# A change to a kernel

A Trainium2 kernel in raw Bass. Each change is traced through the code before it is run; then its result is given, and at the end why.

## The inputs

From the reference program:

~~~python
D_MODEL = 1024
BATCH = 1
SEQ = 512
DEPTH = 1
FOURIER_GROUPS = 4
FOURIER_WIDTH = D_MODEL // 2
FOURIER_GROUP_DIM = FOURIER_WIDTH // FOURIER_GROUPS
MLA_HEADS = 8
QK_NOPE_DIM = 64
QK_ROPE_DIM = 32
V_HEAD_DIM = (D_MODEL // 2) // MLA_HEADS
Q_LORA_RANK = 384
KV_LORA_RANK = 256
Q_BLOCK = 128
ROPE_THETA = 10000.0
D_FF = 2816
NORM_EPS = 1e-6
N_ADA = 9
W_IN_COLS = FOURIER_WIDTH + Q_LORA_RANK + KV_LORA_RANK + QK_ROPE_DIM + 2 * D_MODEL
SPLIT_1 = FOURIER_WIDTH
SPLIT_2 = SPLIT_1 + Q_LORA_RANK
SPLIT_3 = SPLIT_2 + KV_LORA_RANK
SPLIT_4 = SPLIT_3 + QK_ROPE_DIM
HEAD_DIM = 64
NSA_HEADS = 8
NSA_KV = 2
DSA_HEADS = 8
IDX_HEADS = 4
IDX_DIM = 64
CMP_LEN = 32
CMP_STRIDE = 16
CMP_HIDDEN = 2 * HEAD_DIM
SLC_LEN = 64
SLC_TOPN = 16
WIN = 512
DSA_TOPK = 256
D_FF_2 = 4 * D_MODEL
D_MIX = (NSA_HEADS + DSA_HEADS) * HEAD_DIM
EPS = 1e-6
SLC_Q_BLOCK = 16
NEG = -1e30
NSA_COLS = [NSA_HEADS * HEAD_DIM] + [NSA_KV * HEAD_DIM] * 6 + [NSA_HEADS * 3]
D_IN = sum(IN_COLS)
def setup_inputs(seed=0):
    out = dict(first_inputs(seed))
    for name, value in second_inputs(seed + 1).items():
        if name != "x":
            out[name + "_2"] = value
    return out
def setup_inputs(seed=0):
    import zlib
    import numpy as np
    out = dict(_drawn_inputs(seed))
    spreads = {}
    factors = {'ada_b': 4.127,
     'ffn1_norm': 8.0,
     'mix_norm': 8.0,
     'q_norm': 8.0,
     'w_q_up': 8.0,
     'kv_norm': 8.0,
     'w_kv_up': 4.817,
     'w_mla_out': 4.517,
     'ffn2_norm': 8.0,
     'b_ada_2': 3.469,
     'g_pre_mix_2': 4.467,
     'g_post_mix_2': 8.0,
     'g_pre_ffn_2': 8.0,
     'g_post_ffn_2': 8.0,
     'cmp_pe_k_2': 8.0,
     'cmp_pe_v_2': 56.514,
     'cmp_w1_k_2': 3.105,
     'cmp_w2_k_2': 3.165}
    for name, (base, spread) in spreads.items():
        noise = np.random.default_rng([zlib.crc32(name.encode()), seed]).standard_normal(out[name].shape)
        drawn = base * np.exp(spread * noise) if base else spread * noise
        out[name] = __import__('jax').numpy.asarray(drawn.astype(out[name].dtype))
    for name, factor in factors.items():
        out[name] = (out[name] * factor).astype(out[name].dtype)
    return out
~~~

## The kernel

This version passes the check below. Parts that the changes do not touch are left out, as marked.

~~~python
from contextlib import ExitStack
import numpy as np
import concourse.bass as bass
from concourse import mybir
F32 = mybir.dt.float32
F32R = mybir.dt.float32r
I32 = mybir.dt.int32
ALU = mybir.AluOpType
ACT = mybir.ActivationFunctionType
AX = mybir.AxisListType.X
P = 128
D = 1024
T = 512
NC = D // P
NQ = T // P
HT = T // 2
# ... lines 17 to 20 left out
QK = NOPE + ROPE_1
NSA_HEADS, NSA_KV, HD = 8, 2, 64
# ... lines 23 to 30 left out
SLOT = 2048
# ... lines 32 to 34 left out
PT_SLOT = 3 * PT_ROW + 512
# ... lines 36 to 44 left out
FFN_TILES = 2 * sum(ITERS) + 16
W_FFN1 = 0
W_MIX = W_FFN1 + FFN_TILES
# ... lines 48 to 54 left out
W_OUT = W_MLA + 2
W_FFN2 = W_OUT + 4
# ... lines 57 to 67 left out
ADA_START = len(START_STEPS)
# ... lines 69 to 74 left out
V_PE = 256
A_FFN1, A_MIX, A_FFN2, A_PREMIX, A_POSTMIX, A_PREFFN, A_POSTFFN, A_G1, A_G3 = range(0, 72, 8)
X_INIT, X_F1A, X_F1B, X_MIX, X_F2A, X_F2B, X_FINAL, X_ATT, X_END = range(0, 72, 8)
# ... lines 78 to 105 left out
def build(nc, a, out):
    ctx = ExitStack()
    base = -(-nc.sbuf_base // 512) * 512
    used = [base]
    def place(name, shape, dt=F32, at=None):
        n = 4 * int(np.prod(shape[1:]))
        if at is None:
            at = used[0]
            used[0] += -(-n // 32) * 32
        return nc.alloc_sbuf_tensor_at(name, shape, dt, offset=at)
    def sem(name):
        return ctx.enter_context(nc.semaphore(name))
    raw = place("raw", [P, 2, SLOT])
    w_hi = place("w_hi", [P, 2, SLOT], F32R)
    w_lo = place("w_lo", [P, 2, SLOT], F32R)
    xT = place("xT", [P, NC, T])
    h_hi = place("h_hi", [P, NC, T], F32R)
    h_lo = place("h_lo", [P, NC, T], F32R)
    tt = place("tt", [P, 2, T])
    sq = place("sq", [P, 2, T])
    rb = place("rb", [P, T])
    sq_sum = place("sq_sum", [P, T])
    std = place("std", [P, T])
    ones = place("ones", [P, P])
    kst = place("kst", [P, K_COLS])
    vec = place("vec", [P, 320])
    mod = place("mod", [P, 120])
    fac = place("fac", [P, 72])
    cT = place("cT", [P, 2, NC])
    xx = std[:, 2 * P:3 * P]
    warm = place("warm", [P, 1])
    tile_rows = vec[:, 121:122]
    x_sums = std[:, 3 * P:3 * P + NQ]
# ... lines 139 to 144 stand in the diff
    def at(kb):
        assert arena + kb * KB <= end, kb
        return int(arena + kb * KB)
# ... lines 148 to 151 left out
    g_hi = place("g_hi", [P, 16, T], F32R, at=at(0))
    g_lo = place("g_lo", [P, 16, T], F32R, at=at(32))
    sg = place("sg", [P, 2, T], at=at(64))
# ... lines 155 to 160 stand in the diff
    lat = place("lat", [P, 5, T], at=at(36))
    kr_raw = place("kr_raw", [QK, T], at=at(86))
    sq_sum2 = place("sq_sum2", [P, T], at=at(88))
# ... lines 164 to 227 left out
    ps = ctx.enter_context(nc.psum_tensor("ps", [P, 8, 512], F32))
    B_ADA, B_NORM, B_NORM2 = 4, 5, 6
# ... lines 230 to 232 left out
    ROWS_Q = P // NQ
    SCALED_BANKS = {1: (6, 7), 2: (6, 7), 3: (2, 3), 4: (4, 7)}
    def scaled(i, m):
        return ps[:, SCALED_BANKS[i][m % 2]] if i else tt[:, m % 2]
    def norm_bank(i):
        return B_NORM2 if i == 5 else B_NORM
# ... lines 239 to 241 left out
    raw_in = [sem("raw_in0"), sem("raw_in1")]
    hi_done = sem("hi_done")
    split_done = sem("split_done")
    tile_used = sem("tile_used")
# ... lines 246 to 253 left out
    x_ready, y_ready = sem("x_ready"), sem("y_ready")
    n_tr = sem("norm_turned")
    n_sq, n_acc, n_sum, n_std, n_inv, n_rb = (sem(f"norm_{s}") for s in ("sq", "acc", "sum", "std", "inv", "rb"))
    l_sq, l_acc, l_sum, l_std, l_inv, l_rb = (sem(f"lat_{s}") for s in ("sq", "acc", "sum", "std", "inv", "rb"))
    h_t, h_hi_done, h_lo_done = sem("h_t"), sem("h_hi_done"), sem("h_lo_done")
# ... lines 259 to 264 stand in the diff
    q_ev = sem("q_ev")
    win_mm, win_hi, win_free = sem("win_mm"), sem("win_hi"), sem("win_free")
    u_half, u_folded, u_low = sem("u_half"), sem("u_folded"), sem("u_low")
# ... lines 268 to 275 left out
        sem(s) for s in ("gate_mm", "gate_done", "yb_mm", "yb_read", "yb_sum", "yb_hi", "yb_lo"))
# ... lines 277 to 286 left out
    out_tr, out_ev, out_done = sem("out_tr"), sem("out_ev"), sem("out_done")
    wo2_mm = sem("wo2_mm")
    ident = kst[:, K_ID:K_ID + P]
# ... lines 290 to 296 stand in the diff
        return ON_DVE * (i - 1 - (i > N_PREFFN)) + m + 1
    def last_added(i):
        return added(i - 1 if i == N_PREFFN else i, ON_DVE - 1)
# ... lines 300 to 304 left out
    def tile_plan():
# ... lines 306 to 330 left out
        def parts(*names):
            loads, c = [], 0
            for name, n in names:
                first = I2[name] if isinstance(name, str) else I2[name[0]] + name[1]
# ... lines 335 to 352 left out
    arrived = {}
    for n in range(N_TILES):
        loads_before[n % 2] += len(plan[n][0]) if n in plan else 1
        arrived[n] = 16 * loads_before[n % 2]
# ... lines 357 to 368 left out
    def slot(t, n, kc, cols):
        room = t[:, n % 2] if t is raw else split_room(n)[t is w_lo]
        return room[:, 0:kc * cols].rearrange("p (k c) -> p k c", c=cols)
# ... lines 372 to 375 left out
        for iters in ITERS:
# ... lines 377 to 380 left out
    def signal(ins, s, i, per, tiles=1):
        ins.then_inc(tile_used, tiles) if i % per == per - 1 else ins.then_inc(s, 1)
    def wait_product(eng, s, i, per, n0, tiles=1, before=0):
# ... lines 384 to 393 left out
    def wait_rot2(eng, i):
        if ROT2[i][1]:
            eng.wait_ge(tile_used, ROT2[i][0] + 1)
        else:
            eng.wait_ge(rp_mm, 4 + sum(1 - last for _, last in ROT2[:i + 1]))
    @block.sync
    def _(sp):
        sp.dma_start(kst[:, 0:P], a["kst"][:, 0:P]).then_inc(id_in, 16)
        x_rows = a["x"].rearrange("o (c p) d -> p (o c) d", p=P)
        for c in range(NQ):
            sp.dma_start(x_nat[:, c], x_rows[:, c]).then_inc(x_in[c], 16)
# ... lines 405 to 407 left out
        def load_ada(s):
            w, c = ada_rows(s)
            if s < ADA_START + 2:
                sp.wait_ge(row_summed, (1, 4)[s - ADA_START])
            else:
                sp.wait_ge(ada_summed, s - 1 - ROWS)
            sp.dma_start(ada[:, s % 2], w[:, :, c:c + 256]).then_inc(ada_in[s % 2], 16)
# ... lines 415 to 420 stand in the diff
            if not first:
                sp.wait_ge(split_done, n0 + 2 * i + u - 1)
            src = w[:, :, bass.ds((i + it0) * 256, 256)]
            sp.dma_start(slot(raw, n0 + u, NC, 256), src).then_inc(raw_in[(n0 + u) % 2], 16)
        def load_down(n0, w, k0, kc, j, u):
            n = n0 + 2 * j + u
            sp.wait_ge(split_done, n - 1)
            sp.dma_start(slot(raw, n, kc, 256), w[:, k0 + u * kc:k0 + u * kc + kc, 256 * j:256 * j + 256]).then_inc(raw_in[n % 2], 16)
        for i in range(2):
            halves, gate_w, up_w, down_w = ffn_tiles(i)
            for half, (n0, it0, iters) in enumerate(halves):
                i0 = 0
                s0 = (ADA_START, ADA_START + 16, 38, 50)[2 * i + half]
                if n0 == 0:
                    load_gu(0, 0, gate_w, 0, 0, first=True)
                    for q, s in enumerate(START_STEPS):
                        w, c = ada_rows(s)
                        if q == 7:
                            sp.wait_ge(row_summed, 1)
                        sp.dma_start(start_ada(q), w[:, :, c:c + 256]).then_inc(start_in[q], 16)
                        if q == 1:
                            load_gu(0, 0, up_w, 0, 1, first=True)
                    load_gu(0, 1, gate_w, 0, 0)
                    load_ada(s0)
                    load_ada(s0 + 1)
                    sp.dma_start(kst[:, P:K_COLS], a["kst"][:, P:K_COLS]).then_inc(kst_in, 16)
                    load_gu(0, 1, up_w, 0, 1)
# ... lines 448 to 454 stand in the diff
                        s = s0 + u
# ... lines 456 to 461 stand in the diff
                        load_down(n0 + 2 * iters, down_w, 2 * it0, kc, j, u)
                    if i == 0 and j % 2 == 0:
                        for u in range(2):
                            load_ada(s0 + 2 * iters + j + u)
            if i == 0:
                for n in range(W_MIX, W_FFN2):
                    load_tile(n)
            else:
                for n in range(W_IN2, W_FFN3):
                    load_tile(n)
                    if n == W_CMP[0]:
                        for j, name in enumerate(("cmp_w2_k_2", "cmp_w2_k_2", "cmp_w2_v_2")):
                            sp.wait_ge(split_done, n)
                            sp.dma_start(w2sb[:, j, :], a[name].rearrange("o p d -> p (o d)")).then_inc(w2_in, 16)
        up_w, down_w = w2d(a["w_up_2"]), w2d(a["w_down_2"])
        for half in range(2):
            n0 = W_FFN3 + 16 * half
            with sp.Fori(0, 4) as it:
                for u in range(2):
                    sp.wait_ge(split_done, it * 2 + (n0 + u - 1))
                    src = up_w[:, :, bass.ds(it * 512 + (2048 * half + 256 * u), 256)]
                    sp.dma_start(slot(raw, n0 + u, NC, 256), src).then_inc(raw_in[(n0 + u) % 2], 16)
# ... lines 484 to 531 left out
    def turned(t):
        first = PT_SLOT * (2 * (t // 8 % 2) + t % 2)
# ... lines 534 to 541 left out
    def _(pool):
# ... lines 543 to 604 left out
        scaled = [0]
# ... lines 606 to 622 left out
        for half in range(2):
# ... lines 624 to 632 left out
    def _(pe):
# ... lines 634 to 637 left out
        def group(o, n, kc, cols, c0, m, xh, xl, k0=0, start=True, stop=True, middle=None):
            wh, wl = slot(w_hi, n, kc, cols), slot(w_lo, n, kc, cols)
# ... lines 640 to 645 left out
        def pair_of_groups(banks, n, h_ready, first_done=None, high_first=False, middle=None):
            wh, wl = slot(w_hi, n, NC, 256), slot(w_lo, n, NC, 256)
            for k in range(NC):
                if middle is not None and k == NC // 2:
                    middle()
                if high_first:
                    pe.wait_ge(h_hi_done, h_ready + k + 1)
                    for m in range(2):
                        c = slice(P * m, P * m + P)
                        pe.matmul(ps[:, banks[m]], wh[:, k, c], h_hi[:, k], start=k == 0, stop=False)
                        pe.matmul(ps[:, banks[m]], wl[:, k, c], h_hi[:, k], start=False, stop=False)
                pe.wait_ge(h_lo_done, h_ready + k + 1)
                for m in range(2):
                    c = slice(P * m, P * m + P)
                    if high_first:
                        last = pe.matmul(ps[:, banks[m]], wh[:, k, c], h_lo[:, k], start=False, stop=k == NC - 1)
                    else:
                        last = mm3(ps[:, banks[m]], wh[:, k, c], wl[:, k, c], h_hi[:, k], h_lo[:, k], k == 0, k == NC - 1)
                    if first_done is not None and k == NC - 1 and m == 0:
                        last.then_inc(first_done, 1)
            return last
# ... lines 667 to 680 left out
        def norm_sum(i):
            if i:
                pe.wait_ge(n_std, i)
            bank, plain = norm_bank(i), ones[:, 0:ROWS_Q]
            pe.wait_ge(n_acc, last_added(i))
            quarter_sums(bank, sq_sum2 if i == N_FINAL_PRE else sq_sum, plain, True, False)
            for m in range(ON_DVE, NC):
                if m == NC - 1 and i in IDLE_NORMS:
                    idle_products(4, 0)
                pe.wait_ge(n_sq, squared(i, m))
                weight = gain2[:, m:m + 1].broadcast_to([P, ROWS_Q]) if i == N_FINAL_PRE else plain
                last = quarter_sums(bank, sq[:, m % 2], weight, False, m == NC - 1)
            last.then_inc(n_sum, 1)
        def columns_spread(bank):
            for c in range(NQ):
                last = pe.matmul(ps[:, bank, P * c:P * c + P], rb[:, c:c + 1].broadcast_to([P, P]), ident,
                                 start=True, stop=True)
            return last
        def norm_turn(i):
            pe.wait_ge(n_std, i + 1)
            pe.transpose(ps[:, norm_bank(i), P:2 * P], std[:, 0:P], ident).then_inc(n_tr, 1)
        def norm_spread(i):
            if i == N_POSTMIX:
                pe.wait_ge(n_inv, i + 1)
                spread(norm_bank(i), rb[:, 0:P]).then_inc(n_rb, 1)
            else:
                if i in IDLE_NORMS:
                    idle_products(2, 0)
                norm_turn(i)
                if i in IDLE_NORMS:
                    idle_products(2, 0)
                pe.wait_ge(n_inv, i + 1)
                columns_spread(norm_bank(i)).then_inc(n_rb, 1)
                if i in IDLE_NORMS:
                    idle_products(7, 0)
        def final_sum():
            quarter_sums(B_NORM2, sq_sum, ones[:, 0:ROWS_Q], True, False)
            for m in range(ON_DVE, NC):
                last = quarter_sums(B_NORM2, sq[:, m % 2], ones[:, 0:ROWS_Q], False, m == NC - 1)
            last.then_inc(f_sum, 1)
# ... lines 721 to 726 stand in the diff
                pe.wait_ge(ada_rows_ev, i + (s - ADA_START) // 2)
            for q in range(NQ):
                last = pe.matmul(ps[ROWS_Q * q:ROWS_Q * q + ROWS_Q, B_ADA, 0:P], ones[:, 0:ROWS_Q],
                                 ada_sum[:, q // 2, P * (q % 2):P * (q % 2) + P], start=True, stop=True)
            last.then_inc(ada_mm, 2)
        pe.wait_ge(id_in, 16)
        for i in range(2 * NQ):
# ... lines 734 to 736 left out
            if i >= 4:
                pe.wait_ge(x_ready, X_INIT + i - 3)
# ... lines 739 to 748 left out
        def rows_spread():
            pe.wait_ge(n_inv, 1)
            columns_spread(B_NORM).then_inc(n_rb, 1)
# ... lines 752 to 776 left out
        def first_products(u, k):
            wh, wl = slot(w_hi, u, NC, 256), slot(w_lo, u, NC, 256)
# ... lines 779 to 813 left out
        def gate_up(i, half, it):
            f = ffn[i]
            n0, it0, iters = ffn_tiles(i)[0][half]
            x0 = ((X_F1A, X_F1B), (X_F2A, X_F2B))[i][half]
            s0 = (ADA_START, ADA_START + 16, 38, 50)[2 * i + half]
            for u in range(2):
                pe.wait_ge(split_done, it * 2 + (n0 + u + 1))
# ... lines 821 to 827 stand in the diff
            halves = ffn_tiles(i)[0]
            for half, (n0, it0, iters) in enumerate(halves):
                s0 = (ADA_START, ADA_START + 16, 38, 50)[2 * i + half]
                x0 = ((X_F1A, X_F1B), (X_F2A, X_F2B))[i][half]
                first = i == 0 and half == 0
                if first:
                    pe.wait_ge(split_done, 3)
                    pe.wait_ge(f["silu"], 2 + START)
                    pair_of_groups((0, 1), 2, 0).then_inc(tile_used, 1)
                    pe.wait_ge(mod_read, 4)
                    ada_pair(s0)
                    pe.wait_ge(split_done, 4)
                    pe.wait_ge(f["hid"], 2 + START)
                    pair_of_groups((2, 3), 3, 0).then_inc(tile_used, 1)
                    pe.wait_ge(split_done, 5)
                    pe.wait_ge(f["silu"], 4 + START)
                    pair_of_groups((0, 1), 4, 0, middle=lambda: ada_pair(s0 + 2)).then_inc(tile_used, 1)
                    pe.wait_ge(split_done, 6)
# ... lines 846 to 852 stand in the diff
                with pe.Fori(0, 2) as jj:
                    for jo in range(2):
                        pe.wait_ge(x_ready, jj * 4 + (x0 + 2 * jo - 2))
                        for u in range(2):
                            if i == 0 and jo == 1 and u == 1:
                                ada_pair(s0 + 2 * iters, jj)
                            n = n1 + 2 * jo + u
                            pe.wait_ge(split_done, jj * 4 + (n + 1))
                            pe.wait_ge(f["hid"], 2 * it0 + iters * (u + 1) + START)
                            for m in range(2):
                                last = group(ps[:, 2 * jo + m], n, iters, 256, P * m, P, g_hi, g_lo,
                                             k0=iters * u, start=u == 0, stop=u == 1)
                                if u == 1 and m == 0:
# ... lines 866 to 873 stand in the diff
            return group(ps[0:m, g % 4], n, kc, cols, c0, m, xh, xl)
        g = 0
        for j, outs in enumerate((((0, P), (P, P)), ((0, P), (P, P)), ((0, P), (64, QK)), ((0, P), (P, P)), ((0, P), (P, P)))):
# ... lines 877 to 884 stand in the diff
                    for i, (b, s) in enumerate(((B_NORM, sq_sum), (B_NORM2, sq_sum2))):
                        pe.wait_ge(l_acc, (3, 5)[i])
                        quarter_sums(b, s, ones[:, 0:ROWS_Q], True, True).then_inc(l_sum, 1)
                if g == 9:
                    pe.wait_ge(l_inv, 1)
                    spread(B_NORM, rb[:, 2 * P:3 * P])
                    spread(B_NORM2, rb[:, 3 * P:4 * P]).then_inc(l_rb, 1)
                last = win_group(g, n, NC, plan[n][2], c0, m, h_hi, h_lo)
# ... lines 893 to 895 left out
        pe.wait_ge(split_done, n + 1)
        ch, cl = slot(w_hi, n, 1, 256)[:, 0], slot(w_lo, n, 1, 256)[:, 0]
        def along_d(gr):
            pe.wait_ge(win_free, g + gr - 3)
# ... lines 900 to 924 left out
        for j in range(2):
            n = W_FO + j
            pe.wait_ge(split_done, n + 1)
            wh, wl = slot(w_hi, n, 4, 512), slot(w_lo, n, 4, 512)
# ... lines 929 to 1034 left out
        for i in range(8):
            n = W_MLA + i // 4
            if i % 4 == 0:
                pe.wait_ge(split_done, n + 1)
            pe.wait_ge(gate_done, 13 + i) if i < 4 else pe.wait_ge(yb_read, i - 3)
            signal(group(ps[:, i % 4], n, 4, 512, P * (i % 4), P, o_hi, o_lo), yb_mm, i, 4)
        pe.wait_ge(split_done, W_OUT + 1)
        pe.wait_ge(yb_read, 6)
        wh, wl = slot(w_hi, W_OUT, NC, 256), slot(w_lo, W_OUT, NC, 256)
        for k in range(NC):
            pe.wait_ge(yb_lo, k + 1)
            for i in range(2):
                c = slice(P * i, P * i + P)
                last = mm3(ps[:, i], wh[:, k, c], wl[:, k, c], h_hi[:, k], h_lo[:, k], k == 0, k == NC - 1)
                if k == NC - 1:
                    signal(last, wo_mm, i, 2)
        for i in range(2, 8):
            n = W_OUT + i // 2
            if i % 2 == 0:
# ... lines 1054 to 1061 stand in the diff
        norm_spread(N_FINAL_PRE)
        r = [0]
        def proj(n, half, middle=None):
            i = ROT1 + r[0]
            if r[0] == 2:
                pe.wait_ge(n_std, N_FINAL_PRE + 1)
# ... lines 1068 to 1073 left out
        def next_tile(n):
            pe.wait_ge(split_done, n + 1)
# ... lines 1076 to 1078 left out
        signal(pair_of_groups((1, 0), n, 24, rp_mm, high_first=True), rp_mm, 1, 2)
# ... lines 1080 to 1124 left out
        def compress(j):
# ... lines 1126 to 1128 left out
            wh, wl = slot(w_hi, n, 16, P), slot(w_lo, n, 16, P)
# ... lines 1130 to 1236 left out
        plain = ones[:, 0:ROWS_Q]
# ... lines 1238 to 1257 left out
        def four_groups(n, h_ready):
            def products(k, u):
                wh, wl = slot(w_hi, n + u, NC, 256), slot(w_lo, n + u, NC, 256)
# ... lines 1261 to 1279 left out
        for half in range(2):
# ... lines 1281 to 1319 left out
        for m in range(NC):
            pe.wait_ge(x_ready, X_END + m + 1)
# ... lines 1322 to 1333 left out
    def norm_squares(act, i, ready, first, src, chunks=range(NC)):
        for m in chunks:
            act.wait_ge(ready, first + m + 1)
            if m >= 2:
                act.wait_ge(n_acc, added(i, m - 2))
            elif i > 1:
                act.wait_ge(n_acc, last_added(i - 1))
            act.activation(sq[:, m % 2], src[:, m], ACT.Square).then_inc(n_sq, 1)
    def norm_root(act, i):
        act.wait_ge(n_sum, i + 1)
        if i:
# ... lines 1345 to 1353 stand in the diff
        def rows(v, lo, n, r, c=0):
            src = v.rearrange("o (m p) -> (o m) p", p=P) if len(v.shape) == 2 else v.rearrange("(m p) -> m p", p=P)
# ... lines 1356 to 1368 left out
        act.activation(cT[:, 0, :], cT[:, 0, :], ACT.Silu).then_inc(c_ready, 1)
# ... lines 1370 to 1376 left out
        act.activation(std[:, 0:NQ], x_sums, ACT.Sqrt, scale=1.0 / D, bias=eps[:, 0:1]).then_inc(n_std, 1)
# ... lines 1378 to 1383 left out
        def ada_columns(s, i=0):
            act.wait_ge(ada_mm, i * 2 + (s + 2))
            act.wait_ge(mod_in, i * (16 * NQ) + (MOD_START + 8 * NQ * (s - ADA_START)))
            act.copy(ada_rows, ps[:, B_ADA, 0:P]).then_inc(ada_rows_ev, 1)
            act.wait_ge(ada_rows_ev, i + ((s - ADA_START) // 2 + 1))
            for q in range(NQ):
                c = 2 * s + q
                dst = mod[:, c:c + 1] if isinstance(i, int) else mod[:, bass.ds(i * 4 + c, 1)]
                act.dma_start(dst, ada_rows[ROWS_Q * q:ROWS_Q * q + 1, :]).then_inc(mod_in, 16)
        def run_ffn(i):
# ... lines 1394 to 1400 stand in the diff
                        act.activation(sg[:, m], ps[:, m], ACT.Silu).then_inc(f["silu"], 1)
                    ada_columns(s0, it)
                if i == 0 and half == 0:
                    for v in range(2):
                        ada_columns(s0 + 2 * iters + 2 * v)
# ... lines 1406 to 1414 stand in the diff
                root_table(act)
                norm_squares(act, 3, x_ready, X_F2B, xT, chunks=range(4, NC))
# ... lines 1417 to 1419 left out
        for j in range(5):
            act.wait_ge(win_free, j + 1)
            act.wait_ge(l_acc, j - 1) if j >= 2 else act.wait_ge(n_sum, 2)
            act.activation(sq[:, j % 2], lat[:, j], ACT.Square).then_inc(l_sq, 1)
        def fold_high(j):
            wait_product(act, win_mm, 6 + j, 2, W_MIX)
            act.copy(upper_u[:, j % 2], ps[:, (6 + j) % 4, HT:T]).then_inc(u_half, 1)
            act.wait_ge(u_folded, 2 * j + 2)
            act.wait_ge(win_free, 7 + j)
            act.copy(u_hi[:, j], tt[:, j % 2]).then_inc(win_hi, 1)
        def along_d_high(j):
            wait_product(act, win_mm, j, 4, W_DFT_D, before=5)
            act.copy(a_hi[:, j], ps[:, (10 + j) % 4]).then_inc(win_hi, 1)
        def along_s_high(j):
            wait_product(act, win_mm, j, 4, W_DFT_S, before=8)
# ... lines 1435 to 1492 left out
        def exps(t):
# ... lines 1494 to 1496 left out
            act.activation(p1[:, (t + 3) % P1_SLOTS], ps[:, B_S[t % len(B_S)]], ACT.Exp, bias=small1[:, 8 + t % 8:9 + t % 8],
                           scale=QK ** -0.5, accum_out=small1[:, 16 + t % 16:17 + t % 16]).then_inc(at_exp, 1)
# ... lines 1499 to 1510 left out
        act.wait_ge(tile_used, W_QUP + 2)
# ... lines 1512 to 1521 left out
            act.activation(gate[:, i], ps[:, i % 4], ACT.Sigmoid).then_inc(gate_done, 1)
        for i in range(8):
# ... lines 1524 to 1530 stand in the diff
        run_ffn(1)
        norm_root(act, N_FINAL_PRE)
        act.wait_ge(f_sum, 1)
        act.activation(std[:, P:2 * P], ps[:, B_NORM2, 0:P], ACT.Sqrt, scale=1.0 / D, bias=eps[:, 0:1]).then_inc(f_std, 1)
        mod_high(act, 3, 72)
        def raw_copy(i):
# ... lines 1537 to 1540 left out
            for lo in (0, HD):
                first, second = slice(lo, lo + 32), slice(lo + 32, lo + HD)
# ... lines 1543 to 1548 left out
        act.copy(sq_sum[:], ps[:, B_NORM2]).then_inc(f_kept, 1)
# ... lines 1550 to 1574 left out
        def blocks_high(j):
# ... lines 1576 to 1581 left out
            for rows, odd in ((lower, 0), (upper, 1)):
                first = V_PE + 32 * j + odd
# ... lines 1584 to 1650 left out
        for half in range(2):
# ... lines 1652 to 1665 left out
    def _(dve):
        count = [0]
        def step(ins):
            count[0] = count[0] + 1
            ins.then_inc(dve_step, 1)
            dve.wait_ge(dve_step, count[0])
        def column(t, c):
            return t[:, c:c + 1]
# ... lines 1674 to 1683 left out
        def norm_add(i, m):
            dve.wait_ge(n_sq, squared(i, m))
            src = sq[:, m % 2]
            if m == 0:
                if i:
                    dve.wait_ge(n_sum, i)
                if i > 1:
                    dve.wait_ge(n_acc, last_added(i - 1))
                if i == N_FINAL_PRE:
                    step(dve.tensor_scalar(sq_sum2[:], src, column(gain2, 0), None, ALU.mult))
                dve.tensor_copy(sq_sum[:], src).then_inc(n_acc, 1)
            else:
                dve.wait_ge(n_acc, added(i, m - 1))
                if i == N_FINAL_PRE:
                    step(dve.scalar_tensor_tensor(sq_sum2[:], src, column(gain2, m), sq_sum2[:], ALU.mult, ALU.add))
                dve.tensor_tensor(sq_sum[:], sq_sum[:], src, ALU.add).then_inc(n_acc, 1)
        def norm_inverse(i):
            if i == N_POSTMIX:
                dve.wait_ge(n_std, i + 1)
                dve.reciprocal(rb[:, 0:P], std[:, 0:P]).then_inc(n_inv, 1)
            else:
                dve.wait_ge(n_tr, i - (i > N_POSTMIX))
                dve.reciprocal(rb[:, 0:NQ], ps[:, norm_bank(i), P:2 * P:ROWS_Q]).then_inc(n_inv, 1)
        def norm_of(i):
            dve.wait_ge(n_rb, i + 1)
            return ps[:, norm_bank(i)]
        def chunks_then_add(i, chunk):
            for m in range(NC):
# ... lines 1712 to 1717 stand in the diff
                if m is not None:
                    if m >= 2:
                        dve.wait_ge(h_lo_done, 8 * i + m - 1)
                    dve.scalar_tensor_tensor(scaled(i, m), xT[:, m], column(fac, factor + m), inverse,
                                             ALU.mult, ALU.mult).then_inc(h_t, 1)
                if m != chunks[0]:
# ... lines 1724 to 1729 stand in the diff
            step(dve.tensor_scalar(running, w[:, 0], cT[:, c, 0:1], None, ALU.mult))
            for j in range(1, NC):
                ins = dve.scalar_tensor_tensor(dst if j == NC - 1 else running, w[:, j], cT[:, c, j:j + 1], running,
                                               ALU.mult, ALU.add)
                if j < NC - 1:
                    step(ins)
            ins.then_inc(ada_summed, 1)
        def ada_step(s, i=0, per=0):
            b = s % 2
            dve.wait_ge(ada_in[b], i * (8 * per) + 16 * ((s - ADA_START) // 2 + 1))
            dve.wait_ge(ada_mm, i * per + (s - 1))
            weighted_sum(ada_sum[:, b], ps[:, B_RUN, 256 * b:256 * b + 256], ada[:, b], 0 if s < ADA_1 else 1)
        def copy_x(m):
            dve.wait_ge(x_tr, m + 1)
            c, h = divmod(m, 2)
            dve.tensor_copy(xT[:, 4 * h:4 * h + 4, P * c:P * c + P],
                            ps[:, m % 4].rearrange("p (m t) -> p m t", t=P)).then_inc(x_ready, 1)
# ... lines 1747 to 1749 left out
        for lo, hi in ((0, 109), (128, 208), (256, 320)):
            ins = dve.tensor_copy(vec[:, lo:hi], ps[:, B_NORM2, lo:hi])
        ins.then_inc(vec_ready, 1)
# ... lines 1753 to 1758 left out
        reads = [0]
# ... lines 1760 to 1765 left out
        for pair in range(4):
# ... lines 1767 to 1770 left out
            dve.tensor_tensor(m2, p2v, v2v, ALU.add).then_inc(mod_read, 1)
# ... lines 1772 to 1776 left out
        def add_product(bank, m, factor):
            dve.scalar_tensor_tensor(xT[:, m], ps[:, bank], column(fac, factor + m), xT[:, m],
                                     ALU.mult, ALU.add).then_inc(x_ready, 1)
        def block2_factors():
# ... lines 1781 to 1783 left out
            for dst, g, v in ((A_POSTMIX, 72 + 16, V_POSTMIX), (A_POSTFFN, 72 + 40, V_POSTFFN)):
                step(dve.tensor_tensor(fac[:, dst:dst + 8], mod[:, g:g + 8], vec[:, v:v + 8], ALU.mult))
            step(dve.tensor_tensor(fac[:, A_PREMIX:A_PREMIX + 8], fac[:, A_PREMIX:A_PREMIX + 8], vec[:, V_FINAL:V_FINAL + 8], ALU.mult))
        def run_ffn(i):
            f = ffn[i]
            for half, (n0, it0, iters) in enumerate(ffn_tiles(i)[0]):
# ... lines 1790 to 1799 stand in the diff
                        dve.wait_ge(f["silu"], it * 2 + (2 * it0 + m + 1 + START))
                        dve.wait_ge(tile_used, it * 2 + (n0 + 2))
                        k = 2 * it + m
                        dve.wait_ge(f["hid"], it * 2 + (2 * it0 + m + START))
                        step(dve.tensor_tensor(tt[:, m], sg[:, m], ps[:, 2 + m], ALU.mult))
# ... lines 1805 to 1810 stand in the diff
                    step(dve.tensor_scalar(fac[:, A_G1:A_G1 + 8], mod[:, 16:24], 0.5, None, ALU.mult))
# ... lines 1812 to 1818 stand in the diff
                            block2_factors()
                        if m == 2:
                            angles_turns(1, pos2[:])
# ... lines 1822 to 1825 left out
                    if i == 0 and m % 4 == 0:
                        for u in range(2):
                            ada_step(s0 + 2 * iters + m // 2 + u)
                    if m % 2:
                        dve.wait_ge(tile_used, n1 + 2 * (m // 2) + 2)
                    else:
                        dve.wait_ge(down_first, 4 * (2 * i + half) + m // 2 + 1)
                    add_product(m % 4, m, (A_G1, A_G3)[i])
                if half == 0:
# ... lines 1835 to 1842 stand in the diff
        norm_inverse(1)
        dve.wait_ge(ada_summed, ADA_STEPS_1 - ROWS)
        modulated(1, A_MIX, 24)
        read_mod(40, 72, V_ADA1 + 40, ADA_STEPS_1)
        read_mod(72, 2 * ADA_STEPS_1, V_ADA2, ADA_STEPS_1)
        gained(A_FFN2, 56, V_FFN2)
# ... lines 1849 to 1855 stand in the diff
            dve.wait_ge(l_sq, j + 1)
            s = sq_sum if j < 3 else sq_sum2
            if j in (0, 3):
                dve.wait_ge(n_sum, 2)
                dve.tensor_copy(s[:], sq[:, j % 2]).then_inc(l_acc, 1)
            else:
                dve.wait_ge(l_acc, j)
                dve.tensor_tensor(s[:], s[:], sq[:, j % 2], ALU.add).then_inc(l_acc, 1)
        def fold(j):
            f, u = tt[:, j % 2], ps[:, (6 + j) % 4]
            dve.wait_ge(u_half, j + 1)
            first, mirrored = u[:, 1:HT], upper_u[:, j % 2, HT - 1:0:-1]
            dve.tensor_tensor(f[:, 1:HT], first, mirrored, ALU.add).then_inc(u_folded, 1)
            dve.tensor_tensor(f[:, HT + 1:T], first, mirrored, ALU.subtract).then_inc(u_folded, 1)
            dve.tensor_copy(f[:, 0:T:HT], u[:, 0:T:HT]).then_inc(win_free, 1)
            dve.wait_ge(win_hi, j + 1)
            dve.tensor_tensor(u_lo[:, j], tt[:, j % 2], u_hi[:, j].bitcast(F32), ALU.subtract).then_inc(u_low, 1)
            dve.wait_ge(u_low, j + 1)
        def along_d_low(j):
            dve.wait_ge(win_hi, 4 + j + 1)
            dve.tensor_tensor(a_lo[:, j], ps[:, (10 + j) % 4], a_hi[:, j].bitcast(F32), ALU.subtract).then_inc(win_free, 1)
        def along_s_low(j):
            dve.wait_ge(win_hi, 8 + j + 1)
            dve.tensor_tensor(u_lo[:, j], ps[:, (14 + j) % 4], u_hi[:, j].bitcast(F32), ALU.subtract).then_inc(win_free, 1)
# ... lines 1880 to 2006 left out
        for m in range(NC + 1):
            if m < NC:
# ... lines 2009 to 2014 left out
                dve.tensor_tensor(tt[:, m % 2], gate[:, m], ya[:, m], ALU.add).then_inc(yb_sum, 1)
            if m >= 1:
# ... lines 2017 to 2019 left out
                dve.tensor_tensor(h_lo[:, k], tt[:, k % 2], h_hi[:, k].bitcast(F32), ALU.subtract).then_inc(yb_lo, 1)
        def mix_out(m):
# ... lines 2022 to 2028 stand in the diff
        norm_inverse(N_FINAL_PRE)
        modulated(3, A_PREMIX, 72)
# ... lines 2031 to 2043 left out
        def final_norm(m):
            dve.scalar_tensor_tensor(xT[:, m], xT[:, m], column(vec, V_FINAL + m), sq_sum[:],
                                     ALU.mult, ALU.mult).then_inc(x_ready, 1)
# ... lines 2047 to 2134 left out
        def cmp_scores(b):
# ... lines 2136 to 2138 left out
            for gr in range(2):
                ins = dve.tensor_tensor(s.rearrange("p (q g h n) -> p q g h n", q=2, g=2, n=32)[:, :, gr],
# ... lines 2141 to 2224 left out
        def add_normed(factor, first, inverse):
            def chunk(m):
                if m:
                    dve.wait_ge(x_ready, first + m)
                step(dve.scalar_tensor_tensor(tt[:, m % 2], y2[:, m], column(fac, factor + m), inverse, ALU.mult, ALU.mult))
                dve.tensor_tensor(xT[:, m], xT[:, m], tt[:, m % 2], ALU.add).then_inc(x_ready, 1)
# ... lines 2231 to 2268 left out
        for half in range(2):
# ... lines 2270 to 2284 left out
            def down(m):
# ... lines 2286 to 2326 left out
~~~

## The check

Each version is built for the chip and then run in the instruction-level simulator with its race detector on. The run must end, and the outputs must be finite and agree with the reference within bounds. A version can fail by a data race, a semaphore race, a deadlock, NaN or inf, wrong values, a read of memory that it has not written, or a refusal by the build. The simulator fills memory that was never written with NaN and refuses most reads of bytes that still belong to an earlier tile.

## Change 1, to the kernel above

~~~diff
--- before.py
+++ after.py
@@ -139,6 +139,8 @@
     ada_rows = rb[:, 2 * P:3 * P]
     eps, free, tiny = vec[:, 110:112], vec[:, 112:120], vec[:, 120:121]
     gain2, postmix2 = vec[:, 208:216], vec[:, 216:224]
+    shift_out = {1: vec[:, 224:226], 2: vec[:, 226:228]}
+    shift_sum = tt[:, 0, 0:256]
     arena = -(-used[0] // 512) * 512
     end = nc.sbuf_usable_end
     KB = 1024
@@ -155,6 +157,8 @@
     ada = place("ada", [P, 2, NC, 256], at=at(68))
     ada_sum = place("ada_sum", [P, 2, 256], at=at(84))
     ada_more = place("ada_more", [P, 5, NC, 256], at=at(24))
+    z_hi2 = place("z_hi2", [P, NC, T], F32R, at=at(0))
+    z_lo2 = place("z_lo2", [P, NC, T], F32R, at=at(48))
     ya = place("ya", [P, NC, T], at=at(0))
     ln_hi = place("ln_hi", [P, 5, T], F32R, at=at(16))
     ln_lo = place("ln_lo", [P, 5, T], F32R, at=at(26))
@@ -259,6 +263,8 @@
     xf_done, ff_done, cross_sum = (sem(f"second_{s}") for s in ("xf", "ff", "sums"))
     f_sum, f_std, f_inv, f_rb, f_kept = (sem(f"final_{s}") for s in ("sum", "std", "inv", "rb", "kept"))
     down_first = sem("down_first")
+    z_hi_done, z_lo_done, z_used, z_scaled = (sem(f"plain_{s}") for s in ("high", "low", "used", "scaled"))
+    shift_summed, shift_mm = sem("shift_summed"), sem("shift_mm")
     l_t, l_hi_done, l_lo_done = sem("l_t"), sem("l_hi_done"), sem("l_lo_done")
     ffn = [{s: sem(f"ffn{i}_{s}") for s in ("silu", "hid")} for i in (1, 2)]
     f3 = {s: sem(f"ffn3_{s}") for s in ("relu", "sq", "hid")}
@@ -290,7 +296,8 @@
     N_FINAL_PRE = 3
     N_POSTMIX, N_PREFFN = 4, 5
     ON_DVE = NC - 2
-    IDLE_NORMS = (1, 2, N_FINAL_PRE)
+    IDLE_NORMS = (N_FINAL_PRE,)
+    PLAIN = {1: (W_MIX, A_MIX, 24, h_hi, h_lo), 2: (W_FFN2, A_FFN2, 48, z_hi2, z_lo2)}
     def squared(i, m):
         return NC * (i - 1 - (i > N_PREFFN)) + m + 1
     def added(i, m):
@@ -415,6 +422,8 @@
         def load_tile(n):
             loads, kc, cols = plan[n]
             sp.wait_ge(split_done, n - 1)
+            if n == W_MIX + 2:
+                sp.wait_ge(shift_summed, 1)
             for src, c0, m, p0, k0 in loads:
                 sp.dma_start(slot(raw, n, kc, cols)[p0:p0 + src.shape[0], k0:k0 + src.shape[1], c0:c0 + m], src).then_inc(raw_in[n % 2], 16)
         def load_gu(n0, i, w, it0, u, first=False):
@@ -448,7 +457,7 @@
                     load_ada(s0 + 2)
                     load_ada(s0 + 3)
                     i0 = 2
-                with sp.Fori(i0, iters) as it:
+                def load_step(it):
                     for u, w in enumerate((gate_w, up_w)):
                         load_gu(n0, it, w, it0, u)
                     for u in range(2):
@@ -456,6 +465,12 @@
                         w, c = ada_rows(s)
                         sp.wait_ge(ada_summed, it * 2 + (s - 1 - ROWS))
                         sp.dma_start(ada[:, s % 2], w[:, :, bass.ds(it * 512 + c, 256)]).then_inc(ada_in[s % 2], 16)
+                if n0 == W_FFN2:
+                    load_step(0)
+                    sp.wait_ge(shift_summed, 2)
+                    i0 = 1
+                with sp.Fori(i0, iters) as it:
+                    load_step(it)
                 kc = iters
                 for j in range(4):
                     for u in range(2):
@@ -721,6 +736,36 @@
         def final_spread():
             pe.wait_ge(f_inv, 1)
             spread(B_NORM2, rb[:, P:2 * P]).then_inc(f_rb, 1)
+        def plain_tile(i, banks, first_done=None):
+            n, _, _, zh, zl = PLAIN[i]
+            wh, wl = slot(w_hi, n, NC, 256), slot(w_lo, n, NC, 256)
+            for k in range(NC):
+                if k == 2:
+                    pe.wait_ge(shift_summed, i)
+                    for m in range(2):
+                        last = pe.matmul(ps[:, norm_bank(i), 2 * P + m:2 * P + m + 1], shift_sum[:, P * m:P * m + P], ones[:, 0:1],
+                                         start=True, stop=True)
+                    last.then_inc(shift_mm, 1)
+                    norm_sum(i)
+                elif k == 3:
+                    norm_turn(i)
+                elif k == 4:
+                    pe.wait_ge(n_inv, i + 1)
+                    columns_spread(norm_bank(i)).then_inc(n_rb, 1)
+                pe.wait_ge(z_hi_done, 8 * (i - 1) + k + 1)
+                for m in range(2):
+                    c = slice(P * m, P * m + P)
+                    pe.matmul(ps[:, banks[m]], wh[:, k, c], zh[:, k], start=k == 0, stop=False)
+                    pe.matmul(ps[:, banks[m]], wl[:, k, c], zh[:, k], start=False, stop=False)
+                pe.wait_ge(z_lo_done, 8 * (i - 1) + k + 1)
+                for m in range(2):
+                    c = slice(P * m, P * m + P)
+                    last = pe.matmul(ps[:, banks[m]], wh[:, k, c], zl[:, k], start=False, stop=k == NC - 1)
+                    if k == NC - 1 and m == 0 and first_done is not None:
+                        last.then_inc(first_done, 1)
+                if i == 1 and k < NC - 1:
+                    last.then_inc(z_used, 1)
+            last.then_inc(tile_used, 1)
         def ada_pair(s, i=0):
             pe.wait_ge(ada_summed, i * 2 + (s + 2 - ROWS))
             if s > ADA_START or not isinstance(i, int):
@@ -821,7 +866,7 @@
                 pe.wait_ge((f["silu"], f["hid"])[u], it * 2 + (2 * it0 + START))
                 if half:
                     pe.wait_ge(x_ready, x0 - 2 + 2 * u)
-                pair_of_groups((2 * u, 2 * u + 1), n0 + u, (0, 16)[i], high_first=u == 0 and half == 0 and i == 1).then_inc(tile_used, 1)
+                pair_of_groups((2 * u, 2 * u + 1), n0 + u, (0, 16)[i]).then_inc(tile_used, 1)
             ada_pair(s0, it)
         def run_ffn(i):
             f = ffn[i]
@@ -846,7 +891,14 @@
                     pe.wait_ge(f["hid"], 4 + START)
                     pair_of_groups((2, 3), 5, 0).then_inc(tile_used, 1)
                     ada_pair(s0 + 4)
-                with pe.Fori(3 if first else 0, iters) as it:
+                plain = n0 == W_FFN2
+                if plain:
+                    pe.wait_ge(split_done, n0 + 1)
+                    plain_tile(2, (0, 1))
+                    pe.wait_ge(split_done, n0 + 2)
+                    pair_of_groups((2, 3), n0 + 1, 16, high_first=True).then_inc(tile_used, 1)
+                    ada_pair(s0)
+                with pe.Fori(3 if first else 1 if plain else 0, iters) as it:
                     gate_up(i, half, it)
                 pe.wait_ge(f["silu"], 2 * (it0 + iters) + START)
                 n1 = n0 + 2 * iters
@@ -866,8 +918,6 @@
                                     last.then_inc(down_first, 1)
                             last.then_inc(tile_used, 1)
         run_ffn(0)
-        norm_sum(1)
-        norm_spread(1)
         def win_group(g, n, kc, cols, c0, m, xh, xl):
             if g >= 4:
                 pe.wait_ge(win_free, g - 3)
@@ -877,8 +927,11 @@
             n = W_MIX + j
             pe.wait_ge(split_done, n + 1)
             if j == 0:
-                signal(pair_of_groups((0, 1), n, 8, win_mm, high_first=True), win_mm, 1, 2)
-                g = 2
+                plain_tile(1, (0, 1), win_mm)
+                continue
+            if j == 1:
+                signal(pair_of_groups((2, 3), n, 8, win_mm, high_first=True), win_mm, 3, 2)
+                g = 4
                 continue
             for c0, m in outs:
                 if g == 8:
@@ -1054,8 +1107,6 @@
                 pe.wait_ge(split_done, n + 1)
             pe.wait_ge(yb_read, 5 + i) if i < 4 else pe.wait_ge(x_ready, X_MIX + i - 3)
             signal(group(ps[:, i % 4], n, NC, 256, P * (i % 2), P, h_hi, h_lo), wo_mm, i, 2)
-        norm_sum(2)
-        norm_spread(2)
         run_ffn(1)
         norm_sum(N_FINAL_PRE)
         final_sum()
@@ -1345,9 +1396,18 @@
             act.wait_ge(n_rb, i)
         act.activation(std[:, 0:P], ms[:] if i == N_PREFFN else ps[:, norm_bank(i), 0:P], ACT.Sqrt, scale=1.0 / D,
                        bias=(tiny if i == N_FINAL_PRE else eps)[:, 0:1]).then_inc(n_std, 1)
+    def plain_high(act, i, ready, first, chunks=range(NC)):
+        _, factor, _, zh, _ = PLAIN[i]
+        for m in chunks:
+            act.wait_ge(ready, first + m + 1)
+            act.activation(zh[:, m], xT[:, m], ACT.Identity, scale=fac[:, factor + m:factor + m + 1]).then_inc(z_hi_done, 1)
+    def wait_plain_used(eng, m):
+        eng.wait_ge(z_used, m + 1) if m < NC - 1 else eng.wait_ge(tile_used, W_MIX + 1)
     def mod_high(act, i, shift, chunks=range(NC)):
         for m in chunks:
             act.wait_ge(h_t, 8 * i + m + 1)
+            if i == 1:
+                wait_plain_used(act, m)
             act.activation(h_hi[:, m], scaled(i, m), ACT.Identity, bias=mod[:, shift + m:shift + m + 1]).then_inc(h_hi_done, 1)
     @block.scalar
     def _(act):
@@ -1394,7 +1454,13 @@
             f = ffn[i]
             for half, (n0, it0, iters) in enumerate(ffn_tiles(i)[0]):
                 s0 = (ADA_START, ADA_START + 16, 38, 50)[2 * i + half]
-                with act.Fori(0, iters) as it:
+                plain = n0 == W_FFN2
+                if plain:
+                    for m in range(2):
+                        act.wait_ge(z_scaled, m + 1)
+                        act.activation(sg[:, m], ps[:, m], ACT.Silu, bias=shift_out[2][:, m:m + 1]).then_inc(f["silu"], 1)
+                    ada_columns(s0)
+                with act.Fori(1 if plain else 0, iters) as it:
                     for m in range(2):
                         act.wait_ge(tile_used, it * 2 + (n0 + 1))
                         act.wait_ge(f["hid"], it * 2 + (2 * it0 + START))
@@ -1406,9 +1472,11 @@
             if i == 0:
                 root_table(act)
                 for v in range(2):
-                    norm_squares(act, 1, x_ready, X_F1B, xT, chunks=range(4 * v, 4 * v + 2))
-                    ada_columns(s0 + 2 * iters + 2 * v)
-                    norm_squares(act, 1, x_ready, X_F1B, xT, chunks=range(4 * v + 2, 4 * v + 4))
+                    for m in range(4 * v, 4 * v + 4):
+                        if m % 4 == 2:
+                            ada_columns(s0 + 2 * iters + 2 * v)
+                        norm_squares(act, 1, x_ready, X_F1B, xT, chunks=(m,))
+                        plain_high(act, 1, x_ready, X_F1B, chunks=(m,))
             else:
                 norm_squares(act, 3, x_ready, X_F2B, xT, chunks=range(4))
                 sines(tab2, 1)
@@ -1524,7 +1592,9 @@
             act.wait_ge(yb_sum, i + 1)
             act.copy(h_hi[:, i], tt[:, i % 2]).then_inc(yb_hi, 1)
         root_table(act)
-        norm_squares(act, 2, x_ready, X_MIX, xT)
+        for m in range(NC):
+            norm_squares(act, 2, x_ready, X_MIX, xT, chunks=(m,))
+            plain_high(act, 2, x_ready, X_MIX, chunks=(m,))
         norm_root(act, 2)
         mod_high(act, 2, 48)
         act.dma_start(pos2[:], a["positions_2"].broadcast_to([P, T])).then_inc(pos_in, 16)
@@ -1712,6 +1782,33 @@
                 chunk(m)
                 if m < ON_DVE:
                     norm_add(i, m)
+        def plain_low(i, m):
+            _, factor, _, zh, zl = PLAIN[i]
+            dve.wait_ge(z_hi_done, 8 * (i - 1) + m + 1)
+            dve.scalar_tensor_tensor(zl[:, m], xT[:, m], column(fac, factor + m), zh[:, m].bitcast(F32),
+                                     ALU.mult, ALU.subtract).then_inc(z_lo_done, 1)
+        def shift_sums(i):
+            n, _, shift, _, _ = PLAIN[i]
+            dve.wait_ge(raw_in[n % 2], arrived[n])
+            w = raw[:, n % 2].rearrange("p (k c) -> p k c", c=256)
+            step(dve.tensor_scalar(shift_sum, w[:, 0], column(mod, shift), None, ALU.mult))
+            for k in range(1, NC):
+                ins = dve.scalar_tensor_tensor(shift_sum, w[:, k], column(mod, shift + k), shift_sum, ALU.mult, ALU.add)
+                if k < NC - 1:
+                    step(ins)
+            ins.then_inc(shift_summed, 1)
+        def plain_chunks(i, chunk):
+            for m in range(NC):
+                chunk(m)
+                if m < ON_DVE:
+                    norm_add(i, m)
+                if m:
+                    plain_low(i, m - 1)
+                if m == ON_DVE - 1:
+                    shift_sums(i)
+            plain_low(i, NC - 1)
+            dve.wait_ge(shift_mm, i)
+            step(dve.tensor_copy(shift_out[i], ps[:, norm_bank(i), 2 * P:2 * P + 2]))
         def modulated(i, factor, shift, chunks=range(NC)):
             inverse = norm_of(i)
             for m in [*chunks, None]:
@@ -1724,6 +1821,8 @@
                     k = chunks[-1] if m is None else m - 1
                     dve.wait_ge(h_hi_done, 8 * i + k + 1)
                     dve.wait_ge(h_t, 8 * i + k + 1)
+                    if i == 1:
+                        wait_plain_used(dve, k)
                     dve.scalar_tensor_tensor(h_lo[:, k], scaled(i, k), column(mod, shift + k), h_hi[:, k].bitcast(F32),
                                              ALU.add, ALU.subtract).then_inc(h_lo_done, 1)
         def weighted_sum(dst, running, w, c):
@@ -1790,10 +1889,14 @@
                 s0 = (ADA_START, ADA_START + 16, 38, 50)[2 * i + half]
                 if i == 1 and half == 0:
                     dve.wait_ge(h_lo_done, 24)
+                plain = n0 == W_FFN2
+                if plain:
+                    dve.wait_ge(tile_used, n0 + 1)
+                    for m in range(2):
+                        dve.tensor_tensor(ps[:, m], ps[:, m], norm_of(2), ALU.mult).then_inc(z_scaled, 1)
                 start = count[0]
                 per = 14 + 4
-                with dve.Fori(0, iters) as it:
-                    count[0] = it * per + start
+                def hidden_step(it):
                     for u in range(2):
                         ada_step(s0 + u, it, 2)
                     for m in range(2):
@@ -1805,6 +1908,11 @@
                         step(dve.tensor_copy(g_hi[:, bass.ds(k, 1)], tt[:, m:m + 1]))
                         dve.tensor_tensor(g_lo[:, bass.ds(k, 1)], tt[:, m:m + 1], g_hi[:, bass.ds(k, 1)].bitcast(F32),
                                           ALU.subtract).then_inc(f["hid"], 1)
+                if plain:
+                    hidden_step(0)
+                with dve.Fori(1 if plain else 0, iters) as it:
+                    count[0] = it * per + start
+                    hidden_step(it)
                 count[0] = start + per * iters
                 if i == 0 and half == 0:
                     read_mod(16, 40, V_ADA1 + 16, ADA_START + 12)
@@ -1812,7 +1920,7 @@
                 x0 = ((X_F1A, X_F1B), (X_F2A, X_F2B))[i][half]
                 n1 = n0 + 2 * iters
                 def down(m):
-                    if i == 0 and half == 1 and m == 6:
+                    if i == 0 and half == 1 and m == 0:
                         gained(A_MIX, 32, V_MIX)
                     if i == 1 and half == 1:
                         if m == 0:
@@ -1835,8 +1943,10 @@
                     for m in range(NC):
                         down(m)
                     dve.wait_ge(x_ready, x0 + 8)
+                elif i == 0:
+                    plain_chunks(1, down)
                 else:
-                    chunks_then_add((1, 3)[i], down)
+                    chunks_then_add(3, down)
         step(dve.tensor_tensor(gain2[:], vec[:, V_FINAL:V_FINAL + 8], vec[:, V_FINAL:V_FINAL + 8], ALU.mult))
         step(dve.tensor_scalar(gain2[:], gain2[:], EPS, None, ALU.add))
         run_ffn(0)
@@ -1849,7 +1959,11 @@
         step(dve.tensor_scalar(fac[:, A_G3:A_G3 + 8], mod[:, 64:72], 0.5, None, ALU.mult))
         for j in range(5):
             wait_product(dve, win_mm, j, 2, W_MIX)
-            dve.tensor_copy(lat[:, j], ps[:, j % 4]).then_inc(win_free, 1)
+            if j < 2:
+                step(dve.tensor_tensor(ps[:, j], ps[:, j], norm_of(1), ALU.mult))
+                dve.tensor_scalar(lat[:, j], ps[:, j], shift_out[1][:, j:j + 1], None, ALU.add).then_inc(win_free, 1)
+            else:
+                dve.tensor_copy(lat[:, j], ps[:, j % 4]).then_inc(win_free, 1)
         wait_product(dve, win_mm, 5, 2, W_MIX)
         dve.tensor_copy(kr_raw[:], ps[0:QK, 1]).then_inc(win_free, 1)
         for j in range(5):
@@ -2022,7 +2136,7 @@
             wait_product(dve, wo_mm, m, 2, W_OUT)
             dve.scalar_tensor_tensor(xT[:, m], ps[:, m % 4], column(mod, 40 + m), xT[:, m],
                                      ALU.mult, ALU.add).then_inc(x_ready, 1)
-        chunks_then_add(2, mix_out)
+        plain_chunks(2, mix_out)
         norm_inverse(2)
         modulated(2, A_FFN2, 48)
         run_ffn(1)
~~~

### Trace

1. Hunks in order.
- Names `shift_out` in `vec` 224:228; `shift_sum` over `tt[:, 0, 0:256]`.
- `z_hi2` at 0 KB and `z_lo2` at 48 KB, 16 KB each, over the arena.
- New semaphores `z_*` and `shift_*`. `IDLE_NORMS` is cut; the `PLAIN` table is added.
- sp: loads of `W_MIX + 2` and of `W_FFN2 + 2` onward wait for `shift_summed`; step 0 of that Fori is peeled.
- pe: `plain_tile` writes banks 0 and 1 and the norm bank; it replaces `norm_sum`/`norm_spread` for norms 1 and 2 and the first tile of each phase. `W_MIX + 1` becomes a pair in banks 2 and 3.
- act: `plain_high`, waits on `z_used`, a peeled Silu with bias.
- dve: `plain_low`, `shift_sums`, `plain_chunks`, the in-place scaling of banks 0 and 1, a peeled `hidden_step`, `gained(A_MIX)` moved to m == 0.

2. Algebra. z = x·fac, so W·h = (W·z)·inverse + W·shift. `shift_sum[p, c]` sums `w[:, k]` times `mod[:, shift + k]`, and the matmul against `ones[:, 0:1]` sums partitions into [128, 1] for each m. Then `lat` is `ps * norm_of(1) + shift_out[1]`, and FFN2 multiplies by `norm_of(2)` with `shift_out[2]` as the Silu bias. The mathematics agrees.

3. Does `fac[A_MIX]` exist at `plain_high(1, 0)`? `read_mod(16, 40, ...)` runs in half 0, and `gained(A_MIX, 32, V_MIX)` at m == 0 precedes `add_product(0)`, whose `x_ready` ACT awaits at X_F1B + 1. Closed. `A_FFN2` and `mod` 48:56 come from `read_mod(40, 72, ...)` before the second norm.

4. Is `shift_sum` in `tt[:, 0]` disturbed? After norm 1's sum the next printed DVE writer of `tt` is `fold`; after norm 2's it is the peeled `hidden_step`. Both follow `dve.wait_ge(shift_mm, i)` in DVE order, so PE has finished reading. Closed.

5. `z_hi2` and `z_lo2` overlap `g_hi` and `g_lo`. `hidden_step(0)` writes `g_hi` only after `tile_used >= n0 + 2`, while `plain_tile(2)` gives n0 + 1. PE matmuls complete in program order, so the reads are over. The tenants of 48 to 64 KB before that are left out.

6. Raw slots. `shift_sums(1)` reads raw slot W_MIX % 2, refilled by W_MIX + 2, which waits for `shift_summed >= 1`. For norm 2, step 0 loads W_FFN2 + 1 in the other slot and its ada pieces, and step 1 is held by `shift_summed >= 2`. Closed. The ada waits met inside step 0 belong to DVE work before the sum only in part left out.

7. Is h overwritten early? For i = 1 z sits in `h_hi`/`h_lo`, and `mod_high`/`modulated` write the same chunks after `z_used >= m + 1` or `tile_used >= W_MIX + 1`. `z_used` rises on the last matmul of each k below NC - 1, in PE order. Closed.

8. Norm bank. `columns_spread` overwrites columns 256:258, where the shift result lies. DVE copies them before `norm_inverse`, and `columns_spread` waits for `n_inv`. The data survives. But does anything keep the copy away from PE's other writes in that bank? After `last.then_inc(shift_mm, 1)` PE goes directly into `norm_sum(i)`, writing columns 0:128, then `norm_turn`, writing 128:256. The DVE copy waits only on `shift_mm` and, through `plain_low(7)`, on `z_hi_done`. ACT issues Square 7 before `plain_high(7)`, so the last `quarter_sums` may be running as the copy starts, and ACT's root read of the bank is likewise unordered with it. The Trainium skill's PSUM page says two engines in one bank and quadrant collide even at disjoint columns. This stays open as a real hazard.

9. Who has emptied banks 0 and 1 when `plain_tile(1, (0, 1), win_mm)` starts? In half 1 of FFN1 the down products use banks m % 4: m = 0..3 for jj = 0, m = 4..7 for jj = 1. The PE wait is `x_ready >= jj * 4 + (x0 + 2 * jo - 2)`: at jj = 1, jo = 0 it is X_F1B + 2, freeing banks 0 and 1 for m = 4, 5; at jo = 1 it is X_F1B + 4, freeing banks 2 and 3. DVE then reads bank 0 in `add_product(4)` and bank 1 in `add_product(5)`, giving X_F1B + 5 and + 6.

10. PE waits after that: `ada_pair(s0 + 2 * iters, 1)` needs `ada_summed` from `ada_step` at m = 4, which DVE issues before `add_product(4)`; the tile's `split_done`; then `split_done >= W_MIX + 1`; then, at k = 0, `z_hi_done >= 1`. That last value needs only x chunk 0. The first matmul has `start=k == 0` and overwrites bank 0. None of the printed waits implies X_F1B + 5 or + 6.

11. Could an indirect chain close it? The wait that does reach past m = 5 is `pe.wait_ge(shift_summed, i)`, since `shift_sums` follows `down(5)`; it stands at k == 2, after k = 0 and 1 have written. The load of W_MIX waits for `split_done >= W_MIX - 1`, and sp's ada loads depend on ada sums up to m = 0; neither includes `add_product(4)`. The removed `norm_sum(1)` waited for `n_acc` through m = 5 and the later squares, which formerly gave the order. The split code itself is left out, but its inputs are raw arrivals and tile use.

12. Same place for norm 2: W_OUT groups 4 and 5 lie in banks 0 and 1, read by `mix_out(4)` and `(5)`. PE's last wait is `x_ready >= X_MIX + 4` for i = 7. `plain_tile(2, (0, 1))` then needs `z_hi_done >= 9`, one chunk. Again no wait for X_MIX + 6 before k = 0 writes.

13. Counts of `win_mm`: g = 0 and g = 2, the latter now inside the j == 1 pair, each increment it as before; the total is unchanged. `wait_product`'s body is left out, so whether `lat[2]` waits for bank 2's own product cannot be settled.

14. Weighing. Values, NaN and space show no fault. The unordered overwrite of banks 0 and 1 against DVE's chunk 4 and 5 reads exists in both norms and rests on printed waits; in a fast schedule DVE may be ahead, yet nothing enforces it. The norm-bank copy beside `norm_sum` is a second one. A race is the likely first report, with bank 0 the first candidate.

Verdict before the run: it fails with a data race (chance of passing: 23 in 100).

### Result

The version was refused by the build.

~~~text
AssertionError: tensor_tensor: in0 and in1 cannot both be in PSUM; an instruction reads at most one non-scalar input from PSUM (copy one to SBUF first)
  line 2438, in kernel: make(nc, arrays)
  line 2431, in make: build(nc, handles, out)
  line 1735, in build: @block.vector
  line 1963, in _: step(dve.tensor_tensor(ps[:, j], ps[:, j], norm_of(1), ALU.mult))
~~~

## Trying a fix

The message refuses a `tensor_tensor` whose `in0` and `in1` both lie in PSUM; its line 1963 is the new scaling of `lat` groups 0 and 1. `ps[:, j]` is bank 0 or 1, and `norm_of(1)` returns `ps[:, norm_bank(1)]`, bank 5, so both tensor inputs are PSUM. The change added that line. It also added the same pairing in `run_ffn(1)`, where `ps[:, m]` is multiplied by `norm_of(2)`; the build stopped before reaching it. Each multiply needs one operand in SBUF. `lat[:, j]` is the destination anyway, so the product can be copied there and finished in place, releasing the bank by `win_free` afterwards. For the second place `tt[:, 1]` is free: `shift_sum` uses only `tt[:, 0]`, `scaled(2, m)` uses banks 6 and 7, and `hidden_step(0)` writes `tt` later.

~~~diff
--- before.py
+++ after.py
@@ -1893,6 +1893,7 @@
                 if plain:
                     dve.wait_ge(tile_used, n0 + 1)
+                    step(dve.tensor_copy(tt[:, 1], norm_of(2)))
                     for m in range(2):
-                        dve.tensor_tensor(ps[:, m], ps[:, m], norm_of(2), ALU.mult).then_inc(z_scaled, 1)
+                        dve.tensor_tensor(ps[:, m], ps[:, m], tt[:, 1], ALU.mult).then_inc(z_scaled, 1)
                 start = count[0]
                 per = 14 + 4
@@ -1961,6 +1962,7 @@
             wait_product(dve, win_mm, j, 2, W_MIX)
             if j < 2:
-                step(dve.tensor_tensor(ps[:, j], ps[:, j], norm_of(1), ALU.mult))
-                dve.tensor_scalar(lat[:, j], ps[:, j], shift_out[1][:, j:j + 1], None, ALU.add).then_inc(win_free, 1)
+                step(dve.tensor_copy(lat[:, j], ps[:, j]))
+                step(dve.tensor_tensor(lat[:, j], lat[:, j], norm_of(1), ALU.mult))
+                dve.tensor_scalar(lat[:, j], lat[:, j], shift_out[1][:, j:j + 1], None, ALU.add).then_inc(win_free, 1)
             else:
                 dve.tensor_copy(lat[:, j], ps[:, j % 4]).then_inc(win_free, 1)
~~~

Both multiplies now read one PSUM tensor, and every copy is stepped before its reader. The extra `step` in `run_ffn(1)` precedes `start = count[0]`, so `per` still holds, and no space is added. The silu wait orders the later write of `tt[:, 1]`. The main risk was hidden by the refusal: steps 9 to 12 find banks 0 and 1 overwritten by `plain_tile` with no wait for chunks 4 and 5, so a race may well be reported next. Chance of passing: 30 in 100.

The patched version failed with a data race.

~~~text
PsumBankConflict: PSUM bank conflict (core 0): PE WRITE(ps) and the earlier DVE READ(ps) both use PSUM bank 0, partitions 0-31, and nothing orders them: the earlier instruction is DVE instruction #384 and engine PE is only synchronized with DVE instructions through #383. Two engines may not access one 2048-byte PSUM bank within the same 32-partition quadrant at the same time, reads included and whether or not their bytes overlap (here partitions 0-127 on DVE and 0-127 on PE): the bank is one single-ported RAM per partition and the hardware does not arbitrate. On trn2 the NEFF runs to completion and NRT reports TRAINIUM_NC_ERROR_TYPE_PSUM_COLLISION (NRT_EXEC_COMPLETED_WITH_ERR, code 1004), a colliding read can return corrupted data and a colliding Activation or DVE write is mostly dropped; measured for every pairing of a PE write, an Activation read or write and a DVE read or write in one block, clean across quadrants and across banks. Order the two with a semaphore wait, or put them on different banks. (neuron-cc's scheduler fences such pairs, in a pass concourse does not run; Tile s
~~~

### A second try, on top of the first

The run shows the build accepts both multiplies: the first fault is gone, and one it hid shows. PE writes bank 0 unordered with DVE read #384, PE knowing DVE only through #383. Likely #384 is `add_product(4)`, right after the `ada_step` sums that `ada_pair` awaits. Steps 9 to 11 recount it: PE's last waits reach X_F1B + 4, and `z_hi_done >= 1` needs only chunk 0. The change dropped `norm_sum(1)` from before the tile. PE must wait for chunk 5, X_F1B + 6, and X_MIX + 6 for norm 2 (step 12). Step 8's slip is the same in bank 5: `norm_sum` and ACT's root follow `shift_mm` without waiting for DVE's copy to `shift_out`. Moving that copy before `plain_low(i, NC - 1)` lets `z_lo_done >= 8 * i` cover it before `norm_sum`.

~~~diff
--- before.py
+++ after.py
@@ -739,4 +739,5 @@
         def plain_tile(i, banks, first_done=None):
             n, _, _, zh, zl = PLAIN[i]
+            pe.wait_ge(x_ready, (X_F1B, X_MIX)[i - 1] + 6)
             wh, wl = slot(w_hi, n, NC, 256), slot(w_lo, n, NC, 256)
             for k in range(NC):
@@ -747,4 +748,5 @@
                                          start=True, stop=True)
                     last.then_inc(shift_mm, 1)
+                    pe.wait_ge(z_lo_done, 8 * i)
                     norm_sum(i)
                 elif k == 3:
@@ -1807,7 +1809,7 @@
                 if m == ON_DVE - 1:
                     shift_sums(i)
-            plain_low(i, NC - 1)
             dve.wait_ge(shift_mm, i)
             step(dve.tensor_copy(shift_out[i], ps[:, norm_bank(i), 2 * P:2 * P + 2]))
+            plain_low(i, NC - 1)
         def modulated(i, factor, shift, chunks=range(NC)):
             inverse = norm_of(i)
~~~

The first wait orders both tile banks after chunks 4 and 5; the second orders the bank 5 copy before `norm_sum`, hence before ACT's root. Neither closes a cycle: `down(5)` and `mix_out(5)` need only products issued earlier, PE signals `shift_mm` before waiting for low parts, and `Square` 7 needs only DVE's sums. Semaphore totals stay the same. What remains is the left-out tenants of `z_lo2`, of `vec` 224:228 and of the raw slots. Chance of passing: 72 in 100.

The patched version passed the check.

The check's pass confirms the patched program. The program was not run on a chip. Bank 0 is now ordered. The norm 2 wait and the bank 5 hunk were not run alone, so neither is proven. The patch cures, but `z_lo_done >= 8 * i` also waits for `plain_low(i, 7)`, which the order of the copy does not need. "`Square` 7 needs only DVE's sums" is false: `ada_columns` precedes it, awaiting PE's `ada_mm`. `down(5)` and `mix_out(5)` also follow ACT, through `norm_add(i, 4)`. "PE signals `shift_mm` before waiting for low parts" is false as well: at k = 0 and 1 PE waits for low parts 0 and 1 before it signals `shift_mm` at k = 2. DVE writes those two before its copy, so no cycle closes; the wait for all eight comes after the signal.

## Why change 1 failed

The rule that decides the build's refusal is the one the Trainium skill's PSUM page states: a VectorE instruction may take at most one tensor input from PSUM, pointer scalars not counted. Before the change the `lat` copies each read a single PSUM tensor and did no multiplication.

The run of the first try showed a second fault. Two engines may not touch one PSUM bank in the same quadrant at the same time, so semaphore waits have to order two such accesses by different engines, reads included. Before the change, the sums that PE awaited in `norm_sum` ahead of the next tile supplied that order; one chunk of `z_hi_done` does not.

On a chip. The build refuses this version, so no program exists and nothing reaches a chip.

The trace in hindsight. Step 2's algebra is right, but it read `ps * norm_of(1) + shift_out[1]` as algebra only and never asked where the operands live. `modulated` is no precedent for norm 1: its `inverse` is in PSUM, but its other tensor is `xT[:, m]`, in SBUF. Step 14's "Values, NaN and space show no fault" left operand legality out altogether. Its forecast that a race is the likely first report, and the verdict built on it, were wrong: the build refused the version before any race could be reported.

Steps 9 to 11 were right about the fault behind it: once both multiplies were legal, the run reported bank 0. Steps 8 and 12 rest on the same rule and printed waits. No run reported either alone; the patched version orders both.

To carry over. When a change adds a VectorE instruction with two tensor inputs, such as `tensor_tensor` or `scalar_tensor_tensor`, resolve each tensor input to its memory, through helpers such as `norm_of`, and count the PSUM ones, pointer scalars aside; more than one breaks the rule.
